# Transformer block with multi-group attention, pooling, adaptive norms and gated feed-forward

A Trainium2 kernel in Tile, and a series of changes to it. Each change is traced through the code, then its result is given.

The kernel runs one block over 1024 tokens of width 1024: an adaptive RMS norm, projections into six attention units and two pooling units, an output projection with a gated residual, and a gated feed-forward part with a three-tap convolution. Most matmul operands are split into a rounded high part and a remainder, and three products are accumulated in the PSUM tile `PS` of eight banks. In the attention part only the PE order is fixed: `project` advances a `Queue` by one tick per k-step, and the queue places `score`, `turn_p` and `weigh` between the projection matmuls. In the output part the orders of PE, ACT, DVE and Pool are all fixed as written, and `TURN_AT` places the transposes between the `y_mm` and `up_mm` steps. Tile tracks reads and writes, adds the semaphores and hands on the slots of each tag.

## The inputs

The reference program's inputs, by name, type and shape:

~~~text
x: float32 [1, 1024, 1024]
c: float32 [1, 1024]
positions: int32 [1, 1024]
w_ada: float32 [1, 1024, 6144]
b_ada: float32 [1, 6144]
g_pre_mix: float32 [1, 1024]
g_post_mix: float32 [1, 1024]
g_pre_ffn: float32 [1, 1024]
g_post_ffn: float32 [1, 1024]
w_in: float32 [1, 1024, 2560]
w_pool: float32 [1, 4, 64, 64]
b_pool: float32 [1, 4, 64]
pool_scale: float32 [1, 256]
w_out: float32 [1, 512, 1024]
w_up: float32 [1, 1024, 5632]
conv_w: float32 [1, 3, 2816]
conv_b: float32 [1, 2816]
w_down: float32 [1, 2816, 1024]
~~~

## The kernel

This version passes the check below. Parts that the changes do not touch are left out, as marked.

~~~python
from contextlib import ExitStack
import numpy as np
import concourse.bass as bass
import concourse.tile as tile
from concourse import mybir
from concourse._compat import with_exitstack
F32 = mybir.dt.float32
F32R = mybir.dt.float32r
I32 = mybir.dt.int32
AF = mybir.ActivationFunctionType
ALU = mybir.AluOpType
P = 128
S = 1024
D = 1024
NT = S // P
NK = D // P
DFF = 2816
NC_FF = DFF // P
EPS = 1e-6
NEG = -1e30
HD = 64
UW = HD + 2
WINDOWS = (2, 4, 8, 16)
MAGIC = 12582912.0
INV_2PI = float(np.float32(1.0 / (2.0 * np.pi)))
def _two_pi_parts():
    rest, parts = 2.0 * np.pi, []
    for _ in range(4):
        e = np.floor(np.log2(rest)) - 7
        c = np.floor(rest / 2.0**e) * 2.0**e
        parts.append(float(c))
        rest -= c
    parts.append(float(np.float32(rest)))
    return parts
COLS = {}
def _layout():
    at = 0
    for name, n in (
        ("g_pre_mix", 8), ("g_post_mix", 8), ("g_pre_ffn", 8), ("g_post_ffn", 8), ("b_ada", 48), ("c", 8),
        ("b_pool", 2), ("pool_scale", 2), ("conv_b", NC_FF), ("conv_w0", NC_FF), ("conv_w1", NC_FF),
        ("conv_w2", NC_FF), ("freq", 8),
    ):
        COLS[name] = (at, at + n)
        at += n
    return at
NCOL = _layout()
CONST = {}
def _const_layout():
    at = 0
    for name, n in (("ident", P), ("invw", 2), ("invn", 32), ("band", 2 * P), ("pairs", P)):
        CONST[name] = (at, at + n)
        at += n
    return at
NCONST = _const_layout()
LAST_X = (8, 6)
TURN_AT = ((5, 4, 0, 0), (6, 2, 0, 1), (6, 7, 1, 0), (7, 2, 1, 1), (8, 3, 2, 0), (8, 7, 2, 1), (10, 1, 3, 0), (10, 7, 3, 1))
START = "a0 x0 i0 x1 x2 x3 x4 x5 w0 a1 a2 w1 a3 a4 w2 a5 a6 a7 w3 x6 x7 m0"
WARM = (0, 5, 5, 5)
NB = 2
NRM = 6
RT = 3
SPL = 3
MU = 1
LAG_0 = 8
ON_ACT = ((4, 0), (6, 1))
CF = 0
TF = 1
AHEAD = 0
SPACE = 3
LAG_QK, LAG_T, LAG_PV, LAG_AT, LAG_S, LAG_K, GAP = 9, 7, 4, 11, 16, 4, 4
@with_exitstack
def block_kernel(ctx: ExitStack, tc: tile.TileContext, x, pos, cols, rows, consts, w_ada_a, w_ada_b, w_in_u,
                 w_in_p, w_pool, w_out, w_up, w_down, out):
    nc = tc.nc
    cp = ctx.enter_context(tc.tile_pool(name="cp", bufs=1))
    r1 = ctx.enter_context(tc.tile_pool(name="r1", bufs=1))
    wp = ctx.enter_context(tc.tile_pool(name="wp", bufs=6))
    rp = ctx.enter_context(tc.tile_pool(name="rp", bufs=2))
    mr = [None]
    r2 = ctx.enter_context(tc.tile_pool(name="r2", bufs=1))
    sp = ctx.enter_context(tc.tile_pool(name="sp", bufs=2))
    pp = ctx.enter_context(tc.tile_pool(name="pp", bufs=1, space=bass.MemoryType.PSUM))
    PS = pp.tile([P, 8, 512], F32, name="PS")
    def bank(b, n=None):
        return PS[:, b, :] if n is None else PS[:, b, :n]
    def copy(eng, o, i):
        if eng is nc.scalar:
            nc.scalar.activation(o, i, AF.Copy)
        else:
            eng.tensor_copy(o, i)
    cst = cp.tile([P, NCONST], F32, name="cst")
    col = cp.tile([P, NCOL], F32, name="col")
    posi = cp.tile([P, NT], I32, name="posi")
# ... lines 94 to 96 left out
    def cs(name):
        return cst[:, CONST[name][0]:CONST[name][1]]
    def cl(name, j=None):
        a, b = COLS[name]
        return col[:, a:b] if j is None else col[:, a + j:a + j + 1]
    ident, band, pairs = cs("ident"), cs("band"), cs("pairs")
    ones = cp.tile([P, P], F32, name="ones")
    nc.vector.memset(ones, 1.0)
    epst = cp.tile([P, 1], F32, name="epst")
    nc.vector.memset(epst, EPS)
    def root(ssq, n=1):
        sd = sp.tile([P, n], F32, name="sd", tag="sm_sd")
        nc.scalar.activation(sd, ssq, AF.Sqrt, bias=epst, scale=1.0 / D)
        return sd
    def newton(sd, mean, n=1):
        r0 = sp.tile([P, n], F32, name="r0", tag="sm_r0")
        nc.vector.reciprocal(r0, sd)
        v = sp.tile([P, n], F32, name="v", tag="sm_v")
        mean(v)
        if n == 1:
            nc.vector.scalar_tensor_tensor(v, v, r0, r0, op0=ALU.mult, op1=ALU.mult)
        else:
            nc.vector.tensor_mul(v, v, r0)
            nc.vector.tensor_mul(v, v, r0)
        nc.vector.tensor_scalar(v, v, -0.5, 1.5, op0=ALU.mult, op1=ALU.add)
        return r0, v
    def rsqrt_parts(ssq, sd, n=1):
        return newton(sd, lambda v: nc.vector.tensor_scalar(v, ssq, 1.0 / D, EPS, op0=ALU.mult, op1=ALU.add), n)
    def rsqrt_small(ssq, o, n=1):
        r0, v = rsqrt_parts(ssq, root(ssq, n), n)
        nc.vector.tensor_mul(o, v, r0)
    def split(raw, wh, wl, hi_eng=None, lo_eng=None):
        copy(hi_eng or nc.scalar, wh, raw)
        (lo_eng or nc.vector).tensor_tensor(wl, raw, wh.bitcast(F32), ALU.subtract)
    def load_raw(src, n):
        raw = rp.tile([P, n], F32, name="raw", tag="raw")
        nc.sync.dma_start(raw, src)
        return raw
    def load_piece(src, n, lo_eng=None):
        raw = load_raw(src, n)
        wh = wp.tile([P, n], F32R, name="wh", tag="wh")
        wl = wp.tile([P, n], F32R, name="wl", tag="wl")
        split(raw, wh, wl, lo_eng=lo_eng)
        return wh, wl
    xv = x.rearrange("(t p) d -> p t d", p=P)
    def wide(name):
        parts = [r2.tile([P, 2, D], F32, name=f"{name}0", tag="r2a"), r2.tile([P, 2, D], F32, name=f"{name}1", tag="r2b"),
                 r2.tile([P, 4, D], F32, name=f"{name}2", tag="r2c")]
        return [parts[0][:, 0], parts[0][:, 1], parts[1][:, 0], parts[1][:, 1]] + [parts[2][:, i] for i in range(4)]
    xt = wide("xt")
    cact = cp.tile([P, 8], F32, name="cact")
    nc.scalar.activation(cact, cl("c"), AF.Silu)
    cact2 = cp.tile([P, 8], F32, name="cact2")
    ssq = cp.tile([P, NT], F32, name="ssq")
    acol = cp.tile([P, 8], F32, name="acol")
    bcol = cp.tile([P, 8], F32, name="bcol")
    bsc1 = cp.tile([P, 8], F32, name="bsc1")
    b0 = COLS["b_ada"][0]
    nc.vector.tensor_scalar_add(bsc1, col[:, b0 + 8:b0 + 16], 1.0)
    bsc2 = cp.tile([P, 8], F32, name="bsc2")
    nc.vector.tensor_scalar_add(bsc2, col[:, b0 + 32:b0 + 40], 1.0)
    acol2 = cp.tile([P, 8], F32, name="acol2")
    bcol2 = cp.tile([P, 8], F32, name="bcol2")
    hh = r1.tile([P, NK, S], F32R, name="hh", tag="ra")
    hl = r1.tile([P, NK, S], F32R, name="hl", tag="rb")
    def unit_piece(u, j, lo_eng=None):
        return load_piece(w_in_u[u, :, 2 * j:2 * j + 2, :], 768, lo_eng)
    def load_unit(u):
        done = ahead if u == 1 else []
        return done + [unit_piece(u, j, nc.gpsimd if u == 1 else None) for j in range(len(done), 4)]
    def proj_mm(o, t, ws, k):
        wh, wl = ws[k // 2]
        c0 = (k % 2) * 384
        a, b = hh[:, k, t * P:(t + 1) * P], hl[:, k, t * P:(t + 1) * P]
        nc.tensor.matmul(o, a, wh[:, c0:c0 + 384], start=k == 0, stop=False)
        nc.tensor.matmul(o, a, wl[:, c0:c0 + 384], start=False, stop=False)
        nc.tensor.matmul(o, b, wh[:, c0:c0 + 384], start=False, stop=k == 7)
    NS = 6
    ET = mybir.EngineType
    ang = cp.tile([P, NT, 8], F32, name="ang")
    cos = cp.tile([P, NT, 8], F32, name="cos")
    sin = cp.tile([P, NT, 8], F32, name="sin")
    posf = cp.tile([P, NT], F32, name="posf")
    turns = cp.tile([P, NT, 8], F32, name="turns")
    def angles():
        nc.vector.tensor_copy(posf, posi)
        nc.vector.tensor_tensor(ang, posf[:, :, None].to_broadcast([P, NT, 8]),
                                cl("freq")[:, None, :].to_broadcast([P, NT, 8]), ALU.mult)
        nc.vector.tensor_scalar(turns, ang, INV_2PI, MAGIC, op0=ALU.mult, op1=ALU.add)
        nc.vector.tensor_scalar(turns, turns, MAGIC, None, op0=ALU.subtract)
        for part in _two_pi_parts():
            nc.vector.scalar_tensor_tensor(ang, turns, -part, ang, op0=ALU.mult, op1=ALU.add)
        nc.vector.tensor_scalar(ang, ang, 3.1415925, -3.1415925, op0=ALU.min, op1=ALU.max)
        nc.scalar.activation(sin, ang, AF.Sin)
        nc.scalar.activation(cos, ang, AF.Sin, scale=0.5)
        nc.vector.tensor_mul(cos, cos, cos)
        nc.vector.tensor_scalar(cos, cos, -2.0, 1.0, op0=ALU.mult, op1=ALU.add)
    inner = ExitStack()
    bq = inner.enter_context(tc.tile_pool(name="bq", bufs=1))
    uscr = [None] + [tc.dram_tile([S, 2 * UW], F32, name=f"uscr{g}") for g in (1, 2)]
    vscr = [None] + [tc.dram_tile([S, P], F32, name=f"vscr{g}") for g in (1, 2)]
    units = [(2, 0), (1, 0), (0, 0), (2, 1), (1, 1), (0, 1)]
    class Unit:
        def __init__(self, ui, ws):
            self.ui, self.ws = ui, ws
            self.g, self.pr = units[ui]
            self.qs = {}
            self.turned = self.scored = self.free = 0
    def evac(un, t, b):
        m, j = divmod(t, 2)
        if m not in un.qs:
            un.qs[m] = bq.tile([P, 2, 256], F32, name="qs", tag="qs", bufs=2)
        nc.scalar.activation(un.qs[m][:, j], PS[:, b, 0:256], AF.Copy)
        if un.g == 0:
            nc.vector.tensor_copy(un.V[:, t], PS[:, b, 256:384])
            return
        vs = bq.tile([P, P], F32, name="vs", tag="vs", bufs=3)
        nc.vector.tensor_copy(vs, PS[:, b, 256:384])
        if un.g == 1:
            dst = vscr[1].rearrange("(r n i) c -> n i r c", r=4, n=2)[t // 4, 32 * (t % 4):32 * (t % 4) + 32]
        else:
            dst = vscr[2].rearrange("(r i) c -> i r c", r=16)[8 * t:8 * t + 8]
        nc.sync.dma_start(dst, vs)
    def rope(un, m):
        q4 = un.qs[m].rearrange("p t (a d) -> p t a d", d=HD)
        t1, t2 = q4[:, :, :, 0:8], q4[:, :, :, 8:16]
        cb = cos[:, 2 * m:2 * m + 2, None, :].to_broadcast([P, 2, 4, 8])
        sb = sin[:, 2 * m:2 * m + 2, None, :].to_broadcast([P, 2, 4, 8])
        tm = bq.tile([P, 4, 2, 4, 8], F32, name="tm", tag="tm", bufs=2)
        nc.vector.tensor_mul(tm[:, 0], t1, cb)
        nc.vector.tensor_mul(tm[:, 1], t2, sb)
        nc.vector.tensor_mul(tm[:, 2], t2, cb)
        nc.vector.tensor_mul(tm[:, 3], t1, sb)
        nc.vector.tensor_sub(t1, tm[:, 0], tm[:, 1])
        nc.vector.tensor_add(t2, tm[:, 2], tm[:, 3])
    un = Unit(0, None)
    with tc.tile_pool(name="st", bufs=2) as st:
        wa, raws = [], []
        def load(what, i):
# ... lines 236 to 243 left out
            else:
                w = st.tile([P, 8, 256], F32, name="wa", tag="wa", bufs=3)
# ... lines 246 to 249 left out
        def norm_a(t, n=1):
            for i in range(n):
                nc.scalar.activation(hl[:, NK - 1], xt[t + i], AF.Square, accum_out=ssq[:, t + i:t + i + 1])
            roots[t] = root(ssq[:, t:t + n], n)
        def norm_b(t, n=1):
            r0, v = rsqrt_parts(ssq[:, t:t + n], roots[t], n)
            for i in range(n):
                if (t, i) in ON_ACT:
                    nc.vector.tensor_mul(v[:, i:i + 1], v[:, i:i + 1], r0[:, i:i + 1])
                    nc.scalar.activation(xt[t + i], xt[t + i], AF.Copy, scale=v[:, i:i + 1])
                else:
                    nc.vector.tensor_scalar(xt[t + i], xt[t + i], r0[:, i:i + 1], v[:, i:i + 1], op0=ALU.mult,
                                            op1=ALU.mult)
        def mods(kc, part):
            if kc >= NK:
                return
            w = wa[kc]
            if part == 0:
                accs[kc] = st.tile([P, 2, 256], F32, name="acc", tag="acc", bufs=2)
                for i in range(2):
                    nc.vector.tensor_scalar_mul(accs[kc][:, i], w[:, 4 * i], cact[:, 4 * i:4 * i + 1])
            for j in ((1,), (2, 3))[part]:
                for i in range(2):
                    kb = 4 * i + j
                    nc.vector.scalar_tensor_tensor(accs[kc][:, i], w[:, kb], cact[:, kb:kb + 1], accs[kc][:, i],
                                                   op0=ALU.mult, op1=ALU.add)
            if part:
                nc.vector.tensor_add(accs[kc][:, 0], accs[kc][:, 0], accs[kc][:, 1])
        def colsum(kc):
            for i in range(2):
                nc.tensor.matmul(PS[:, 7, 256 + i:257 + i], accs[kc][:, 0, i * P:(i + 1) * P], ones[:, 0:1],
                                 start=True, stop=True)
        def columns(kc):
            nc.vector.tensor_scalar(acol[:, kc:kc + 1], PS[:, 7, 257:258], bsc1[:, kc:kc + 1], cl("g_pre_mix", kc),
                                    op0=ALU.add, op1=ALU.mult)
            nc.vector.tensor_add(bcol[:, kc:kc + 1], PS[:, 7, 256:257], cl("b_ada", kc))
        def turn(kc, ts_):
            for t in ts_:
                nc.tensor.transpose(PS[:, 6 + t // 4, (t % 4) * P:(t % 4 + 1) * P], xt[t][:, kc * P:(kc + 1) * P],
                                    ident)
        def warm(n):
            for _ in range(n):
                nc.tensor.matmul(bank(5, P), ones, ones, start=True, stop=True)
        def turn_rest(g):
            for k in range(4 * g, 4 * g + 4):
                for t in range(NS, NT):
                    c = (k % 4) * 2 + t - NS
                    nc.tensor.transpose(PS[:, 6 + c // 4, (c % 4) * P:(c % 4 + 1) * P], xt[t][:, k * P:(k + 1) * P],
                                        ident)
        def h_rest(g):
            h32 = st.tile([P, 8, 256], F32, name="wa", tag="wa", bufs=3)[:, 0:4]
            for i in range(4):
                k = 4 * g + i
                nc.scalar.activation(h32[:, i], PS[:, 6 + i // 2, (i % 2) * 256:(i % 2) * 256 + 256], AF.Identity,
                                     bias=bcol[:, k:k + 1], scale=acol[:, k:k + 1])
            copy(nc.scalar, hh[:, 4 * g:4 * g + 4, NS * P:], h32)
            return h32
        def l_rest(g, h32):
            nc.vector.tensor_tensor(hl[:, 4 * g:4 * g + 4, NS * P:], h32,
                                    hh[:, 4 * g:4 * g + 4, NS * P:].bitcast(F32), ALU.subtract)
        def piece(j):
            wh = wp.tile([P, 768], F32R, name="wh", tag="wh")
            wl = wp.tile([P, 768], F32R, name="wl", tag="wl")
            split(raws[j], wh, wl, lo_eng=nc.gpsimd)
            ws.append((wh, wl))
        def proj(kc, part, ts_=range(NS)):
            wh, wl = ws[kc // 2]
            cc = slice((kc % 2) * 384, (kc % 2) * 384 + 384)
            for t in ts_:
                if part:
                    nc.tensor.matmul(bank(t, 384), hl[:, kc, t * P:(t + 1) * P], wh[:, cc], start=False, stop=kc == 7)
                else:
                    a = hh[:, kc, t * P:(t + 1) * P]
                    nc.tensor.matmul(bank(t, 384), a, wh[:, cc], start=kc == 0, stop=False)
                    nc.tensor.matmul(bank(t, 384), a, wl[:, cc], start=False, stop=False)
        def h_chunk(kc):
            h32 = st.tile([P, NS * P], F32, name="h32", tag="h32")
            nc.scalar.activation(h32, PS[:, 6:8, :].rearrange("p a b -> p (a b)")[:, 0:NS * P], AF.Identity,
                                 bias=bcol[:, kc:kc + 1], scale=acol[:, kc:kc + 1])
            copy(nc.scalar, hh[:, kc, 0:NS * P], h32)
            if kc == 6:
                return h32
            low(kc, h32, nc.vector if kc == 7 else nc.gpsimd)
        def low(kc, h32, eng):
            eng.tensor_tensor(hl[:, kc, 0:NS * P], h32, hh[:, kc, 0:NS * P].bitcast(F32), ALU.subtract)
# ... lines 335 to 337 left out
            def loads(n):
                for _ in range(n):
                    if at[0] < len(order):
                        load(order[at[0]][0], int(order[at[0]][1]))
                        at[0] += 1
# ... lines 343 to 404 left out
    gtg = cp.tile([P, D], F32, name="gtg", tag="gtg")
    def mod_acc(s, hf):
        acc = cp.tile([P, 512], F32, name="macc", tag="macc")
        for kb in range(8):
            raw = mr[0].tile([P, 512], F32, name="mraw", tag="mraw", bufs=2)
            nc.sync.dma_start(raw, w_ada_b[s, hf, kb])
            if kb == 0:
                nc.vector.tensor_scalar_mul(acc, raw, cact2[:, 0:1])
            else:
                nc.vector.scalar_tensor_tensor(acc, raw, cact2[:, kb:kb + 1], acc, op0=ALU.mult, op1=ALU.add)
        return acc
    def mod_row(s, brow, grow, o, mb, hf, later):
        acc = mod_acc(s, hf)
        sl = slice(hf * 512, (hf + 1) * 512)
        def fin():
            nc.tensor.matmul(bank(mb), ones, acc, start=True, stop=True)
            for r, op in ((brow, ALU.add), (grow, ALU.mult)):
                rw = mr[0].tile([P, 512], F32, name="mraw", tag="mraw", bufs=2)
                nc.sync.dma_start(rw, rows[r:r + 1, sl].to_broadcast([P, 512]))
                nc.vector.tensor_tensor(o[:, sl], bank(mb) if op == ALU.add else o[:, sl], rw, op)
        later(fin)
    def mod_col(s, mb, hf, use, later):
        acc = mod_acc(s, hf)
        m = bank(mb)
        def fin():
            for i in range(4):
                nc.tensor.matmul(m[:, i:i + 1], acc[:, i * P:(i + 1) * P], ones[:, 0:1], start=True, stop=True)
            use(m[:, 0:4], slice(4 * hf, 4 * hf + 4))
        later(fin)
    def fin_shift(m, sl):
        nc.vector.tensor_add(bcol2[:, sl], m, col[:, b0 + 24:b0 + 32][:, sl])
    def fin_scale(m, sl):
        nc.vector.tensor_add(acol2[:, sl], m, bsc2[:, sl])
        nc.vector.tensor_mul(acol2[:, sl], acol2[:, sl], cl("g_pre_ffn")[:, sl])
    PAD = 16
    class Queue:
        def __init__(self):
            self.slot, self.tasks, self.n, self.flush = 0, [], 0, False
        def at(self, due, fn, ok=None):
            self.n += 1
            self.tasks.append((due, self.n, fn, ok))
        def after(self, lag, fn, ok=None):
            self.at(self.slot + lag, fn, ok)
        def run(self, everything=False):
            self.flush = everything
            while True:
                due = [x for x in sorted(self.tasks, key=lambda x: x[:2])
                       if (everything or x[0] <= self.slot) and (x[3] is None or x[3]())]
                if not due:
                    return
                self.tasks.remove(due[0])
                due[0][2]()
        def tick(self):
            self.slot += 1
            self.run()
    Q = Queue()
    wo = []
    ORDER = (2, 1, 3, 0)
    def y_bank(t):
        return 2 * t if t < 4 else 2 * ((t - 4) % 3)
    def y_part(t, hf, i):
        pb, c = y_bank(t), ORDER[i]
        wh, wl = wo[c]
        sl = slice(hf * 512, (hf + 1) * 512)
        a, b = cat[c][0][:, t * P:(t + 1) * P], cat[c][1][:, t * P:(t + 1) * P]
        nc.tensor.matmul(bank(pb + hf), a, wh[:, sl], start=i == 0, stop=False)
        nc.tensor.matmul(bank(pb + hf), a, wl[:, sl], start=False, stop=False)
        nc.tensor.matmul(bank(pb + hf), b, wh[:, sl], start=False, stop=i == 3)
    with tc.tile_pool(name="bp", bufs=1) as bp, tc.manual_schedule(engines={ET.PE}):
# ... lines 474 to 476 left out
        def new_v():
            return bp.tile([P, NT, P], F32, name="V", tag="V", bufs=2)
        def tbank():
            tb[0] ^= 1
            return tb[0]
        def turn_qk(un, m):
            if m == 0:
                un.qT = bp.tile([P, S], F32, name="qT", tag="qT")
                un.kT = bp.tile([P, S], F32, name="kT", tag="kT")
            qs = un.qs[m]
            b = 6 + m if un.ui == 0 and m < 2 else tbank()
            for a in range(2):
                for j in range(2):
                    i = 2 * a + j
                    nc.tensor.transpose(PS[:, b, i * P:(i + 1) * P], qs[:, j, a * P:(a + 1) * P], ident)
            for a, dst in ((0, un.qT), (1, un.kT)):
                i = PS[:, b, a * 256:(a + 1) * 256]
                if un.g == 0:
                    o = dst[:, m * 256:(m + 1) * 256]
# ... lines 496 to 502 left out
                copy(nc.scalar if a else nc.vector, o, i)
            if un.g and m == 3:
                nc.sync.dma_start(un.V, vscr[un.g].rearrange("(b p) c -> p b c", p=P))
            un.turned = m + 1
            un.ready = Q.slot + LAG_K
        def project(un, prev):
            def mm(t, lo=0, hi=NK):
                for k in range(lo, hi):
                    proj_mm(bank(t % 2, 384), t, un.ws, k)
                    Q.tick()
            def turned(m):
                Q.after(LAG_QK if un.ui else LAG_0, lambda: turn_qk(un, m), lambda: prev is None or prev.scored == NT)
            if un.ui == 0:
                turned(0)
                for m in (1, 2):
                    mm(m + 5, 0, 4)
                    for t in range(2 * m, 2 * m + 2):
                        evac(un, t, t)
                    rope(un, m)
                    turned(m)
            for m in range(0 if un.ui else 3, 4):
                for t in range(2 * m, 2 * m + 2):
                    mm(t, 0 if un.ui else 4)
                    evac(un, t, t % 2)
                rope(un, m)
                turned(m)
        def attend(un, start, gap=GAP, blocks=range(NT)):
            for i, b in enumerate(blocks):
                need = 4 if un.g else b // 2 + 1
                Q.at(start + gap * i, lambda b=b: score(un, b),
                     lambda b=b, need=need: un.scored >= b and (Q.slot >= un.free or Q.flush) and (
                         un.turned > need or un.turned == need and (Q.slot >= un.ready or Q.flush)))
        def score(un, b):
            g, qT, kT = un.g, un.qT, un.kT
            two = (g == 0 and b > 0) or (g == 1 and b % 2 == 1)
            nk = 2 if two else 1
            k0 = b - 1 if two else b
            mask = pairs if g == 2 else (band if two else band[:, P:2 * P])
            pm = bp.tile([P, 2, 256], F32, name="pm", tag="pm", bufs=2)
            U = bp.tile([P, 2, UW], F32, name="U", tag="U" if g else "U0", bufs=4)
            for h in range(2):
                hs = slice(64 * h, 64 * h + 64)
                nc.tensor.matmul(PS[:, 2 + h, 0:nk * P], qT[hs, b * P:(b + 1) * P], kT[hs, k0 * P:(b + 1) * P],
                                 start=True, stop=True)
            for h in range(2):
                nc.vector.tensor_tensor_reduce(out=pm[:, h, 0:nk * P], in0=PS[:, 2 + h, 0:nk * P], in1=mask,
                                               op0=ALU.add, op1=ALU.max, scale=1.0, scalar=-3e38,
                                               accum_out=U[:, h, HD:HD + 1])
            nm = bp.tile([P, 2], F32, name="nm", tag="nm", bufs=2)
            nc.vector.tensor_scalar_mul(nm, U[:, :, HD], -0.125)
            for h in range(2):
                nc.scalar.activation(pm[:, h, 0:nk * P], pm[:, h, 0:nk * P], AF.Exp, bias=nm[:, h:h + 1],
                                     scale=0.125, accum_out=U[:, h, HD + 1:HD + 2])
            un.scored = b + 1
            un.free = Q.slot + SPACE
            Q.after(LAG_T, lambda: turn_p(un, b, pm, U, nk, k0))
        def turn_p(un, b, pm, U, nk, k0):
            tbk = tbank()
            for h in range(2):
                for kb in range(nk):
                    i = h * nk + kb
                    nc.tensor.transpose(PS[:, tbk, i * P:(i + 1) * P], pm[:, h, kb * P:(kb + 1) * P], ident)
            pt = bp.tile([P, 512], F32, name="pt", tag="pt", bufs=2)
            copy(nc.scalar if b % 2 else nc.vector, pt[:, 0:2 * nk * P], bank(tbk, 2 * nk * P))
            Q.after(LAG_PV, lambda: weigh(un, b, pt, U, nk, k0))
        def weigh(un, b, pt, U, nk, k0):
            g = un.g
            for h in range(2):
                for kb in range(nk):
                    i = h * nk + kb
                    nc.tensor.matmul(PS[:, 6, h * HD:(h + 1) * HD], pt[:, i * P:(i + 1) * P],
                                     un.V[:, k0 + kb, h * HD:(h + 1) * HD], start=kb == 0, stop=kb == nk - 1)
            copy(nc.vector if b % 2 else nc.scalar, U[:, :, 0:HD], bank(6, P).rearrange("p (h d) -> p h d", h=2))
# ... lines 576 to 583 left out
        def merge(pr, b, U):
            us = [U]
            for g in (1, 2):
                R = bp.tile([P, 2, UW], F32, name="R", tag=f"R{g}", bufs=2)
                nc.sync.dma_start(R.rearrange("p h c -> p (h c)"), uscr[g][b * P:(b + 1) * P])
                us.append(R)
            sm = bp.tile([P, 3, 2], F32, name="sm", tag="sm", bufs=2)
            mx = bp.tile([P, 2], F32, name="mx", tag="mx", bufs=2)
            nc.vector.tensor_max(mx, us[1][:, :, HD], us[2][:, :, HD])
            nc.vector.tensor_max(mx, mx, us[0][:, :, HD])
            for g in range(3):
                nc.vector.tensor_sub(sm[:, g], us[g][:, :, HD], mx)
            nc.scalar.activation(sm, sm, AF.Exp, scale=0.125)
            dn = bp.tile([P, 4, 2], F32, name="dn", tag="dn", bufs=2)
            for g in range(3):
# ... lines 599 to 603 left out
            at = bp.tile([P, 2, HD], F32, name="at", tag="at", bufs=2)
            for h in range(2):
                nc.vector.tensor_scalar_mul(at[:, h], us[1][:, h, 0:HD], sm[:, 1, h:h + 1])
                for g in (2, 0):
                    nc.vector.scalar_tensor_tensor(at[:, h], us[g][:, h, 0:HD], sm[:, g, h:h + 1], at[:, h],
                                                   op0=ALU.mult, op1=ALU.add)
            Q.after(LAG_AT, lambda: turn_a(pr, b, at))
        def turn_a(pr, b, at):
            tbk = tbank()
            nc.tensor.transpose(bank(tbk, P), at.rearrange("p h d -> p (h d)"), ident)
            ch, cw = cat[2 + pr]
            sl = slice(b * P, (b + 1) * P)
            nc.scalar.activation(ch[:, sl], bank(tbk, P), AF.Copy)
            nc.vector.tensor_tensor(cw[:, sl], bank(tbk, P), ch[:, sl].bitcast(F32), ALU.subtract)
        wpd = bp.tile([P, 2, P], F32, name="wpd", tag="wpd")
        bps = bp.tile([P, 2], F32, name="bps", tag="bps")
        def pool_setup():
            nc.vector.memset(wpd, 0.0)
            for c in range(2):
                for i in range(2):
                    nc.sync.dma_start(wpd[64 * i:64 * i + 64, c, 64 * i:64 * i + 64], w_pool[c, 64 * i:64 * i + 64])
            nc.vector.tensor_mul(bps, cl("b_pool"), cl("pool_scale"))
        def pool(c, w, u, lag):
# ... lines 627 to 638 left out
            sa = rp.tile([P, PAD + S], F32, name="sa", tag="raw")
            sb = rp.tile([P, PAD + S], F32, name="sb", tag="raw")
# ... lines 641 to 652 left out
            invn = cst[:, CONST["invn"][0] + 16 * c:CONST["invn"][0] + 16 * c + 16]
            nc.vector.scalar_tensor_tensor(dst[:, PAD + 16:], src[:, PAD + 16:], iw, u[:, PAD + 16:], op0=ALU.mult,
                                           op1=ALU.subtract)
            nc.vector.tensor_mul(dst[:, PAD:PAD + 16], src[:, PAD:PAD + 16], invn)
            nc.vector.tensor_sub(dst[:, PAD:PAD + 16], dst[:, PAD:PAD + 16], u[:, PAD:PAD + 16])
            ch = r2.tile([P, 2, S], F32R, name=f"cat{c}", tag="r2a" if c else "r2b")
            cat[c] = (ch[:, 0], ch[:, 1])
            for hf in range(2):
                Q.after(lag + 3 * hf, lambda hf=hf: pool_mix(c, u, dst, hf))
        def pool_mix(c, u, mix, hf):
            sl = slice(PAD + hf * 512, PAD + (hf + 1) * 512)
            nc.tensor.matmul(bank(7), wpd[:, c], mix[:, sl], start=True, stop=True)
            nc.scalar.activation(u[:, sl], bank(7), AF.Identity, bias=bps[:, c:c + 1], scale=cl("pool_scale", c))
            split(u[:, sl], *[x[:, hf * 512:(hf + 1) * 512] for x in cat[c]])
        prev = None
        for ui in range(5):
# ... lines 669 to 671 left out
            if prev is not None:
                attend(prev, Q.slot + LAG_S)
            if ui == 1:
                catB = r2.tile([P, 2, 2, S], F32R, name="catB", tag="r2c")
                cat[2:4] = [(catB[:, 0, c], catB[:, 1, c]) for c in range(2)]
            if ui == 4:
                wps = [load_piece(w_in_p[1], 1024)]
            nxt = load_unit(ui + 1)
            if MU <= ui <= MU + 2:
                for hf, lag in ((0, 30), (1, 62)):
                    later = lambda f, lag=lag: Q.after(lag, f)
                    if ui == MU:
                        mod_row(0, 2, 6, gtg, 7, hf, later)
                    else:
                        mod_col(ui - MU, 7, hf, fin_shift if ui == MU + 1 else fin_scale, later)
            project(un, prev)
            ws, prev = nxt, un
        pool_setup()
        un = Unit(5, ws)
        un.V = new_v()
        attend(prev, Q.slot + LAG_S)
        pool(1, wps[0], r2.tile([P, PAD + S], F32, name="u1", tag="r2b"), 14)
        wps.append(load_piece(w_in_p[0], 1024))
        attend(un, Q.slot + 24)
        project(un, prev)
        wo += [load_piece(w_out[c], 1024) for c in range(4)]
        pool(0, wps[1], bp.tile([P, PAD + S], F32, name="u0", tag="V", bufs=2), 12)
# ... lines 699 to 707 left out
    h2h = r1.tile([P, NK, S], F32R, name="h2h", tag="ra")
    h2l = r1.tile([P, NK, S], F32R, name="h2l", tag="rb")
    x1d = tc.dram_tile([S, D], F32, name="x1d")
    x1v = x1d.rearrange("(t p) d -> p t d", p=P)
    with tc.tile_pool(name="ep", bufs=1) as ep:
        st8 = [{} for _ in range(NT)]
        def y_mm(t, lo, hi):
            for n in range(lo, hi):
                y_part(t, n % 2, n // 2)
        def y_stats(t):
            d = st8[t]
            yv = PS[:, y_bank(t):y_bank(t) + 2, :].rearrange("p a b -> p (a b)")
            d["xr"] = ep.tile([P, D], F32, name="xr", tag="xr", bufs=2)
            nc.sync.dma_start(d["xr"], xv[:, t])
            d["xn"] = ep.tile([P, 2, D], F32, name="xn", tag="xn", bufs=3) if t % 2 == 0 else st8[t - 1]["xn"]
            d["q"] = ep.tile([P, 4], F32, name="q1", tag="q1", bufs=3)
            d["x1"] = d["xn"][:, t % 2]
            junk = ep.tile([P, D], F32, name="junk", tag="junk")
            nc.scalar.activation(junk, yv, AF.Square, accum_out=d["q"][:, 0:1])
            d["sd"] = root(d["q"][:, 0:1])
        def y_norm(t):
            d = st8[t]
            yv = PS[:, y_bank(t):y_bank(t) + 2, :].rearrange("p a b -> p (a b)")
            r0, v = rsqrt_parts(d["q"][:, 0:1], d["sd"])
            nc.vector.tensor_mul(d["q"][:, 1:2], v, r0)
            nc.vector.scalar_tensor_tensor(d["x1"], yv, d["q"][:, 1:2], gtg, op0=ALU.mult, op1=ALU.mult)
            nc.gpsimd.tensor_tensor(d["x1"], d["x1"], d["xr"], ALU.add)
            nc.sync.dma_start(x1v[:, t], d["x1"])
        def x_stats(t):
            d = st8[t]
            junk = ep.tile([P, D], F32, name="junk", tag="junk")
            nc.scalar.activation(junk, d["x1"], AF.Square, accum_out=d["q"][:, 2:3])
            d["sd"] = root(d["q"][:, 2:3])
        def x_norm(t):
            d = st8[t]
            r0, v = rsqrt_parts(d["q"][:, 2:3], d["sd"])
            nc.vector.tensor_scalar(d["x1"], d["x1"], r0, v, op0=ALU.mult, op1=ALU.mult)
        def x_turn(m, r):
            xn = st8[2 * m]["xn"]
            for i in range(4):
                for j in range(2):
                    k = 4 * r + i
                    c = (2 * i + j) * P
                    nc.tensor.transpose(PS[:, 6 + c // 512, c % 512:c % 512 + P], xn[:, j, k * P:(k + 1) * P], ident)
        def h_split(m, r):
            h32 = ep.tile([P, 4, 256], F32, name="h32b", tag="h32", bufs=2)
            for i in range(4):
                k = 4 * r + i
                nc.scalar.activation(h32[:, i], PS[:, 6 + i // 2, (i % 2) * 256:(i % 2) * 256 + 256], AF.Identity,
                                     bias=bcol2[:, k:k + 1], scale=acol2[:, k:k + 1])
            sl = slice(m * 256, (m + 1) * 256)
            split(h32, h2h[:, 4 * r:4 * r + 4, sl], h2l[:, 4 * r:4 * r + 4, sl], hi_eng=nc.vector,
                  lo_eng=nc.vector if m == 3 else nc.gpsimd)
        wu = {}
        def up_load(c, i):
            wu[c, i] = load_piece(w_up[c, i], 1024)
        def up_mm(c, i, hf, b, lo=0, hi=NK):
            wh, wl = wu[c, i]
            for k in range(lo, hi):
                a, e = h2h[:, k, hf * 512:(hf + 1) * 512], h2l[:, k, hf * 512:(hf + 1) * 512]
                ks = slice(k * P, (k + 1) * P)
                nc.tensor.matmul(bank(b), wh[:, ks], a, start=k == 0, stop=False)
                nc.tensor.matmul(bank(b), wh[:, ks], e, start=False, stop=False)
                nc.tensor.matmul(bank(b), wl[:, ks], a, start=False, stop=k == 7)
        TURNS = {(t, n): (m, r) for t, n, m, r in TURN_AT}
        up_load(0, 0)
        up_load(0, 1)
        with tc.manual_schedule(engines={ET.PE, ET.Activation, ET.DVE, ET.Pool}):
            def slot(key):
                if key in TURNS:
                    x_turn(*TURNS[key])
                    h_split(*TURNS[key])
            def step(t):
                y_stats(t)
                if t:
                    x_stats(t - 1)
                y_norm(t)
                if t:
                    x_norm(t - 1)
            for t in range(3):
                y_mm(t, 6, 8)
                step(t)
            for t in range(3, NT):
                for n in range(8):
                    slot((t, n))
                    y_mm(t, n, n + 1)
                step(t)
            for i, (c, j, b) in enumerate(((0, 1, 2), (0, 0, 0), (1, 0, 4))):
                if i == 0:
                    up_load(1, 0)
                for n in range(8):
                    slot((8 + i, n))
                    if (8 + i, n) == LAST_X:
                        x_stats(NT - 1)
                        x_norm(NT - 1)
                    up_mm(c, j, 0, b, n, n + 1)
    with tc.tile_pool(name="fp", bufs=1) as fp:
        mr[0] = fp
        ya = wide("ya")
        gtf = cp.tile([P, D], F32, name="gtf", tag="gtg")
        def up(c):
            g = 4 if c == 1 else 0
            for i, pb in ((0, g), (1, 2)):
                if (c, i) not in wu:
                    up_load(c, i)
                for hf in range(2):
                    if hf or c > 1 or (c, i) == (1, 1):
                        up_mm(c, i, hf, pb + hf)
            gt = PS[:, g:g + 2, :].rearrange("p a b -> p (a b)")
            vl = PS[:, 2:4, :].rearrange("p a b -> p (a b)")
            cv = fp.tile([P, S], F32, name="cv", tag="cv", bufs=2)
            nc.scalar.activation(cv, gt, AF.Identity, bias=cl("conv_b", c), scale=cl("conv_w2", c))
            nc.vector.scalar_tensor_tensor(cv[:, 1:], gt[:, :S - 1], cl("conv_w1", c), cv[:, 1:], op0=ALU.mult,
                                           op1=ALU.add)
            nc.vector.scalar_tensor_tensor(cv[:, 2:], gt[:, :S - 2], cl("conv_w0", c), cv[:, 2:], op0=ALU.mult,
                                           op1=ALU.add)
            nc.scalar.activation(cv, cv, AF.Gelu_apprx_tanh)
            nc.vector.tensor_mul(cv, cv, vl)
            gh = fp.tile([P, S], F32R, name="gh", tag="gh", bufs=4)
            gl = fp.tile([P, S], F32R, name="gl", tag="gl", bufs=4)
# ... lines 828 to 830 left out
        def down_mm(group, t, hf):
            db[0] = (db[0] + 1) % 4
            o = bank(4 + db[0])
            sl = slice(hf * 512, (hf + 1) * 512)
            ts_ = slice(t * P, (t + 1) * P)
            for i, ((gh, gl), (wh, wl)) in enumerate(group):
                e = i == len(group) - 1
                nc.tensor.matmul(o, gh[:, ts_], wh[:, sl], start=i == 0, stop=False)
                nc.tensor.matmul(o, gh[:, ts_], wl[:, sl], start=False, stop=False)
                nc.tensor.matmul(o, gl[:, ts_], wh[:, sl], start=False, stop=e)
            return o
        def down(group, first):
            for t in range(NT):
                for hf in range(2):
                    o = down_mm(group, t, hf)
                    y = ya[t][:, hf * 512:(hf + 1) * 512]
                    if first:
                        copy(nc.vector if hf else nc.scalar, y, o)
                    else:
                        nc.vector.tensor_add(y, y, o)
        def down_last(group):
            d = [{} for _ in range(NT)]
            def half(t, hf):
                sl = slice(hf * 512, (hf + 1) * 512)
                o = down_mm(group, t, hf)
                y = ya[t][:, sl]
                nc.vector.tensor_add(y, y, o)
                q = d[t]["q"]
                nc.scalar.activation(bank(hf), y, AF.Square, accum_out=q[:, hf:hf + 1])
                nc.gpsimd.tensor_tensor(d[t]["yg"][:, sl], y, gtf[:, sl], ALU.mult)
            def mean(t):
                q = d[t]["q"]
                nc.vector.tensor_scalar(q[:, 2:3], q[:, 0:1], 1.0 / D, EPS, op0=ALU.mult, op1=ALU.add)
                d[t]["sd"] = sp.tile([P, 1], F32, name="sd", tag="sm_sd")
                nc.scalar.activation(d[t]["sd"], q[:, 1:2], AF.Sqrt, bias=q[:, 2:3], scale=1.0 / D)
            def scale(t):
                q, sd = d[t]["q"], d[t]["sd"]
                r0, v = newton(sd, lambda v: nc.vector.tensor_scalar(v, q[:, 1:2], 1.0 / D, q[:, 2:3], op0=ALU.mult,
                                                                     op1=ALU.add))
                nc.vector.tensor_mul(q[:, 3:4], v, r0)
            def finish(t, hf):
                q, o, yg, xr = (d[t][n] for n in ("q", "o", "yg", "xr"))
                sl = slice(hf * 512, (hf + 1) * 512)
                nc.vector.scalar_tensor_tensor(o[:, sl], yg[:, sl], q[:, 3:4], xr[:, sl], op0=ALU.mult, op1=ALU.add)
                nc.sync.dma_start(out[t * P:(t + 1) * P, sl], o[:, sl])
            for t in range(NT):
                d[t]["xr"] = load_raw(x1v[:, t], 1024)
                d[t]["q"] = fp.tile([P, 4], F32, name="q2", tag="q2", bufs=3)
                d[t]["o"] = fp.tile([P, D], F32, name="o", tag="cv", bufs=2)
                d[t]["yg"] = fp.tile([P, D], F32, name="yg", tag="gl", bufs=4)
# ... lines 881 to 909 left out
    def chunks(v):
        return np.asarray(v).reshape(-1, P).T
# ... lines 912 to 945 left out
def kernel(**inputs):
# ... lines 947 to 950 left out
    for name, a in _host(inputs).items():
        a = np.ascontiguousarray(a)
        arrays[f"in_{name}_dram"] = a
        args.append(nc.dram_tensor(f"in_{name}_dram", a.shape, mybir.dt.from_np(a.dtype), kind="ExternalInput").ap())
    args.append(nc.dram_tensor("out_0_dram", (1, S, D), F32, kind="ExternalOutput").ap()[0])
# ... lines 956 to 960 left out
~~~

## The check

Each version is built for the chip and then run in the instruction-level simulator with its race detector on. The run must end, and the outputs must be finite and agree with the reference within bounds. A version can fail by a data race (a PSUM bank conflict among them), a semaphore race, a deadlock, NaN or inf, wrong values, a read of memory that it has not written, or a refusal by the build. The simulator fills memory that was never written with NaN and refuses most reads of bytes that still belong to an earlier tile. Tile gives a tile its slot at its first write; tiles of one tag take their slots in the order in which the code first writes them, while other ready work may be reordered; a deadlock over slots is found when the kernel is built.

## Change 1, to the kernel above

~~~diff
--- before.py
+++ after.py
@@ -60,12 +60,16 @@
 NRM = 6
 RT = 3
 SPL = 3
-MU = 1
+MU = 2
 LAG_0 = 8
 ON_ACT = ((4, 0), (6, 1))
 CF = 0
 TF = 1
 AHEAD = 0
+MLAG = (20, 50)
+WT = 0
+XR = 6
+X1 = 2
 SPACE = 3
 LAG_QK, LAG_T, LAG_PV, LAG_AT, LAG_S, LAG_K, GAP = 9, 7, 4, 11, 16, 4, 4
 @with_exitstack
@@ -104,9 +108,9 @@
     nc.vector.memset(ones, 1.0)
     epst = cp.tile([P, 1], F32, name="epst")
     nc.vector.memset(epst, EPS)
-    def root(ssq, n=1):
+    def root(ssq, n=1, scale=1.0 / D):
         sd = sp.tile([P, n], F32, name="sd", tag="sm_sd")
-        nc.scalar.activation(sd, ssq, AF.Sqrt, bias=epst, scale=1.0 / D)
+        nc.scalar.activation(sd, ssq, AF.Sqrt, bias=epst, scale=scale)
         return sd
     def newton(sd, mean, n=1):
         r0 = sp.tile([P, n], F32, name="r0", tag="sm_r0")
@@ -678,7 +682,7 @@
                 wps = [load_piece(w_in_p[1], 1024)]
             nxt = load_unit(ui + 1)
             if MU <= ui <= MU + 2:
-                for hf, lag in ((0, 30), (1, 62)):
+                for hf, lag in enumerate(MLAG):
                     later = lambda f, lag=lag: Q.after(lag, f)
                     if ui == MU:
                         mod_row(0, 2, 6, gtg, 7, hf, later)
@@ -741,14 +745,14 @@
         def x_norm(t):
             d = st8[t]
             r0, v = rsqrt_parts(d["q"][:, 2:3], d["sd"])
-            nc.vector.tensor_scalar(d["x1"], d["x1"], r0, v, op0=ALU.mult, op1=ALU.mult)
+            nc.vector.tensor_scalar(d["xr"], d["x1"], r0, v, op0=ALU.mult, op1=ALU.mult)
         def x_turn(m, r):
-            xn = st8[2 * m]["xn"]
             for i in range(4):
                 for j in range(2):
                     k = 4 * r + i
                     c = (2 * i + j) * P
-                    nc.tensor.transpose(PS[:, 6 + c // 512, c % 512:c % 512 + P], xn[:, j, k * P:(k + 1) * P], ident)
+                    nc.tensor.transpose(PS[:, 6 + c // 512, c % 512:c % 512 + P], st8[2 * m + j]["xr"][:, k * P:(k + 1) * P],
+                                        ident)
         def h_split(m, r):
             h32 = ep.tile([P, 4, 256], F32, name="h32b", tag="h32", bufs=2)
             for i in range(4):
@@ -784,6 +788,7 @@
                 y_norm(t)
                 if t:
                     x_norm(t - 1)
+            root(cat[WT][0][:, S - 1:S].bitcast(F32), scale=0.0)
             for t in range(3):
                 y_mm(t, 6, 8)
                 step(t)
~~~

The change sets `MU` to 2 with lags from `MLAG`, makes `x_norm` write and `x_turn` read `xr`, and adds a `root` call on `cat[WT]` before the steps. Two things are to be checked: whether the `fin` matmuls on bank 7 keep clear of its other users, and whether `xr` with `bufs=2` frees slots for later `y_stats` loads before `x_turn` must run.

From unit 1 on, `project` ticks once per `proj_mm`, 64 times a unit. With `MLAG = (20, 50)` both `fin` calls of units 2, 3 and 4 fall inside that unit's own `project`. `turn_qk` takes bank 7 only while `un.ui == 0`, and `pool_mix` is queued after the loop. Bank 7 is clear at each `fin`.

In `y_stats`, `xr` keeps `bufs=2`, and `x_turn` reads `st8[2 * m + j]["xr"]`. Rows 0 and 1 hold both slots until `x_turn(0, 1)`, which `TURN_AT` puts at `(6, 2)`. The load of row 2 waits for it.

The Pool add of `y_norm(2)` waits for that load, and `x_stats(2)` waits for the add. ACT order is fixed, so `h_split(0, 0)`, issued at `(5, 4)`, stands behind `x_stats(2)` of step 3. `x_turn(0, 1)` overwrites banks 6 and 7, which `h_split(0, 0)` must read first. The transpose waits on ACT, ACT on Pool, Pool on the load, and the load on the transpose: the circle closes.

Verdict: it deadlocks.

Result: the version deadlocked.

~~~text
DeadlockException: Deadlock detected!
Tile xr_4212 (needed by I-4213, InstDMACopy from kernel.py::725) is waiting for a slot of tag 'xr' (without tag= or offset=, a tile's tag is its name) of pool 'ep' (bufs=2); all of that tag's slots are held by xr_4154, xr_4178.
Tile raw_4867 (needed by I-4868, InstDMACopy from kernel.py::137) is waiting for a slot of tag 'raw' (without tag= or offset=, a tile's tag is its name) of pool 'rp' (bufs=2); all of that tag's slots are held by raw_4563, raw_4803.
If the tiles on a line above must be live at the same time, raise bufs= for their tag or give some of them another tag.
  line 961, in kernel: with tile.TileContext(nc) as tc:
~~~

## Change 2, to the kernel above

~~~diff
--- before.py
+++ after.py
@@ -66,6 +66,9 @@
 CF = 0
 TF = 1
 AHEAD = 0
+WT = 0
+XR = 6
+X1 = 2
 SPACE = 3
 LAG_QK, LAG_T, LAG_PV, LAG_AT, LAG_S, LAG_K, GAP = 9, 7, 4, 11, 16, 4, 4
 @with_exitstack
@@ -104,9 +107,9 @@
     nc.vector.memset(ones, 1.0)
     epst = cp.tile([P, 1], F32, name="epst")
     nc.vector.memset(epst, EPS)
-    def root(ssq, n=1):
+    def root(ssq, n=1, scale=1.0 / D):
         sd = sp.tile([P, n], F32, name="sd", tag="sm_sd")
-        nc.scalar.activation(sd, ssq, AF.Sqrt, bias=epst, scale=1.0 / D)
+        nc.scalar.activation(sd, ssq, AF.Sqrt, bias=epst, scale=scale)
         return sd
     def newton(sd, mean, n=1):
         r0 = sp.tile([P, n], F32, name="r0", tag="sm_r0")
@@ -717,11 +720,10 @@
         def y_stats(t):
             d = st8[t]
             yv = PS[:, y_bank(t):y_bank(t) + 2, :].rearrange("p a b -> p (a b)")
-            d["xr"] = ep.tile([P, D], F32, name="xr", tag="xr", bufs=2)
+            d["xr"] = ep.tile([P, D], F32, name="xr", tag="xr", bufs=XR)
             nc.sync.dma_start(d["xr"], xv[:, t])
-            d["xn"] = ep.tile([P, 2, D], F32, name="xn", tag="xn", bufs=3) if t % 2 == 0 else st8[t - 1]["xn"]
+            d["x1"] = ep.tile([P, D], F32, name="x1", tag="x1", bufs=X1)
             d["q"] = ep.tile([P, 4], F32, name="q1", tag="q1", bufs=3)
-            d["x1"] = d["xn"][:, t % 2]
             junk = ep.tile([P, D], F32, name="junk", tag="junk")
             nc.scalar.activation(junk, yv, AF.Square, accum_out=d["q"][:, 0:1])
             d["sd"] = root(d["q"][:, 0:1])
@@ -741,14 +743,14 @@
         def x_norm(t):
             d = st8[t]
             r0, v = rsqrt_parts(d["q"][:, 2:3], d["sd"])
-            nc.vector.tensor_scalar(d["x1"], d["x1"], r0, v, op0=ALU.mult, op1=ALU.mult)
+            nc.vector.tensor_scalar(d["xr"], d["x1"], r0, v, op0=ALU.mult, op1=ALU.mult)
         def x_turn(m, r):
-            xn = st8[2 * m]["xn"]
             for i in range(4):
                 for j in range(2):
                     k = 4 * r + i
                     c = (2 * i + j) * P
-                    nc.tensor.transpose(PS[:, 6 + c // 512, c % 512:c % 512 + P], xn[:, j, k * P:(k + 1) * P], ident)
+                    nc.tensor.transpose(PS[:, 6 + c // 512, c % 512:c % 512 + P], st8[2 * m + j]["xr"][:, k * P:(k + 1) * P],
+                                        ident)
         def h_split(m, r):
             h32 = ep.tile([P, 4, 256], F32, name="h32b", tag="h32", bufs=2)
             for i in range(4):
@@ -784,6 +786,7 @@
                 y_norm(t)
                 if t:
                     x_norm(t - 1)
+            root(cat[WT][0][:, S - 1:S].bitcast(F32), scale=0.0)
             for t in range(3):
                 y_mm(t, 6, 8)
                 step(t)
~~~

The change gives `xr` six slots and `x1` its own two-slot tile, has `x_norm` write and `x_turn` read `xr`, and adds a `root` call on `cat[WT]`. Two things are to be checked: whether each `xr` slot is released by `x_turn` before the `y_stats` load that reuses it is needed, and whether the `cat[WT]` column is written before the added `root` reads it.

`XR` is 6, so rows 0 to 5 take the six `xr` slots, and rows 6 and 7 need those of rows 0 and 1. `TURN_AT` puts the last transpose of these two, `x_turn(0, 1)`, at `(6, 2)`, ahead of `step(6)`, where row 6 is loaded. Nothing in front of it on the four fixed engines reads `xr` of row 6 or 7, so both slots come free. An `x1` slot is last used on DVE by `x_norm(t)` in `step(t + 1)`, ahead of `y_norm(t + 2)`, and the store to `x1v` waits only for the Pool add of its row, so two suffice.

The second half of `pool_mix` for `c` 0 writes columns 512 to 1023 of `cat[0][0]` through `split`. In the kernel above, `y_part` for row 7 reads columns 896 to 1023 there, since `ORDER[3]` is 0, and no line from the start of `ep` to that matmul calls the queue. The write is therefore issued before the block, and Tile makes the added `root` wait for it. No line reads the result of that `root`.

Verdict: it passes the check.

Result: the version passed the check.

## Change 3, on top of change 2

~~~diff
--- before.py
+++ after.py
@@ -60,12 +60,13 @@
 NRM = 6
 RT = 3
 SPL = 3
-MU = 1
+MU = 2
 LAG_0 = 8
 ON_ACT = ((4, 0), (6, 1))
 CF = 0
 TF = 1
 AHEAD = 0
+MLAG = (20, 50)
 WT = 0
 XR = 6
 X1 = 2
@@ -681,7 +682,7 @@
                 wps = [load_piece(w_in_p[1], 1024)]
             nxt = load_unit(ui + 1)
             if MU <= ui <= MU + 2:
-                for hf, lag in ((0, 30), (1, 62)):
+                for hf, lag in enumerate(MLAG):
                     later = lambda f, lag=lag: Q.after(lag, f)
                     if ui == MU:
                         mod_row(0, 2, 6, gtg, 7, hf, later)
~~~

The change moves the `mod_row` and `mod_col` work one unit later by setting `MU` to 2 and takes its lags from `MLAG`. Two things are to be checked: whether the single `macc` slot passes from one half to the next without a cycle through PE order, and whether each `fin` is done with bank 7 before `pool_mix` and the other users of that bank write it.

`mod_acc` takes `macc` from `cp`, one slot, and is called for both halves before `project`. The DVE writes of half 1 wait for the `fin` matmul of half 0, due 20 ticks into the 64 of `project`. In front of it in that `project`, PE has the projections and the queue's scores and transposes, which read nothing from `macc`. Only PE order is fixed in this block, so the waiting DVE writes hold up no `evac` or `rope`. The `rw` tiles of `mod_row` follow the eight `mraw` tiles of half 1, but the half 0 matmul reads no `rw`, so it frees `macc` first. The slot passes on without a circle.

Units 2, 3 and 4 satisfy `MU <= ui <= MU + 2`, all inside `range(5)`. Their `fin` calls come at ticks 20 and 50, inside each `project`, so all six are issued before the code after the loop queues `pool_mix`. `turn_qk` takes bank 7 only while `un.ui == 0`. Each later `fin` or `pool_mix` on the bank waits for the DVE or ACT read of the one before, so no sum is overwritten early.

Verdict: it passes the check.

Result: the version passed the check.

## Change 4, on top of change 2

~~~diff
--- before.py
+++ after.py
@@ -786,7 +786,6 @@
                 y_norm(t)
                 if t:
                     x_norm(t - 1)
-            root(cat[WT][0][:, S - 1:S].bitcast(F32), scale=0.0)
             for t in range(3):
                 y_mm(t, 6, 8)
                 step(t)
~~~

The change removes the `root` call on `cat[WT]` whose result no later instruction reads, leaving the steps to begin with `y_mm`. Two things are to be checked: whether the `sm_sd` slots still serve the `root` calls of `y_stats` and `x_stats` in order, and whether the six `xr` slots are released by `x_turn` in time for later loads.

`root` allocates `sd` under `sm_sd`, two slots in `sp`. The steps call it 16 times: once in `step(0)`, twice in each of steps 1 to 7, and once at `LAST_X`. ACT issues `y_stats(t)` before `x_stats(t - 1)`, and DVE takes the reciprocals in the same order in `y_norm(t)` and `x_norm(t - 1)`. Each `sd` reuses the slot of two calls back, whose reciprocal lies in an earlier step or in front of the steps, so ACT never waits for DVE work that needs its own later output. The deleted call returned a tile that no line read.

`XR` is 6 for 8 rows, so only rows 6 and 7 reuse slots, those of rows 0 and 1. Both are last read by `x_turn(0, 1)` at `(6, 2)`. It needs `x_norm(0)` and `x_norm(1)`, from steps 1 and 2, and the read of banks 6 and 7 by `h_split(0, 0)`, which ACT meets after step 4. The loads belong to `step(6)` and `step(7)`, and nothing in front of that transpose reads them. Both slots are released in time.

Verdict: it passes the check.

Result: the version passed the check.

## Change 5, to the kernel above

~~~diff
--- before.py
+++ after.py
@@ -748,7 +748,8 @@
                 for j in range(2):
                     k = 4 * r + i
                     c = (2 * i + j) * P
-                    nc.tensor.transpose(PS[:, 6 + c // 512, c % 512:c % 512 + P], xn[:, j, k * P:(k + 1) * P], ident)
+                    nc.tensor.transpose(PS[:, 6 + c // 512, c % 512:c % 512 + P], st8[2 * m + j]["xr"][:, k * P:(k + 1) * P],
+                                        ident)
         def h_split(m, r):
             h32 = ep.tile([P, 4, 256], F32, name="h32b", tag="h32", bufs=2)
             for i in range(4):
~~~

The change makes `x_turn` transpose from `st8[2 * m + j]["xr"]` in place of the `xn` tile, with `x_norm` and `y_stats` left as printed. Two things are to be checked: whether `xr` holds the normalised rows when `x_turn` reads it, and whether the two `xr` slots can be handed to later `y_stats` loads given where `x_turn` stands in PE order.

`x_norm` writes its scaled rows to `d["x1"]`, a half of `xn`. `xr` is written only by `nc.sync.dma_start(d["xr"], xv[:, t])` and read by the Pool add of `y_norm`. `x_turn` would thus transpose raw input rows and give the feed-forward part wrong values. That fault shows only in a run; the slots are settled earlier, when the kernel is built.

`xr` has `bufs=2`. Rows 0 and 1 take both slots, and `x_turn(0, 0)` at `(5, 4)` and `x_turn(0, 1)` at `(6, 2)` still have to read them. The load of row 2 in `step(2)` waits for `(6, 2)`. The Pool add of row 2 waits for the load, and `x_stats(2)` in `step(3)` waits for the add.

ACT keeps written order, so `h_split(0, 0)`, behind `x_stats(2)`, cannot read banks 6 and 7. PE may not overwrite those banks with `x_turn(0, 1)` before that read. The transpose that frees the slot waits, through ACT and Pool, for the load that wants it.

Verdict: it deadlocks.

Result: the version deadlocked.

~~~text
DeadlockException: Deadlock detected!
Tile xr_4210 (needed by I-4211, InstDMACopy from kernel.py::721) is waiting for a slot of tag 'xr' (without tag= or offset=, a tile's tag is its name) of pool 'ep' (bufs=2); all of that tag's slots are held by xr_4152, xr_4176.
Tile raw_4865 (needed by I-4866, InstDMACopy from kernel.py::133) is waiting for a slot of tag 'raw' (without tag= or offset=, a tile's tag is its name) of pool 'rp' (bufs=2); all of that tag's slots are held by raw_4561, raw_4801.
If the tiles on a line above must be live at the same time, raise bufs= for their tag or give some of them another tag.
  line 957, in kernel: with tile.TileContext(nc) as tc:
~~~
